# A change to a kernel

A Trainium2 kernel in raw Bass. Each change is traced through the code before it is run; then its result is given, and at the end why.

## The inputs

From the reference program:

~~~python
D_MODEL = 1024
BATCH = 1
SEQ = 256
DEPTH = 2
HEAD_DIM = 64
N_ATTN_HEADS = 8
N_KV_HEADS = 2
GQA_GROUP = N_ATTN_HEADS // N_KV_HEADS
ATTN_WIDTH = N_ATTN_HEADS * HEAD_DIM
KV_WIDTH = N_KV_HEADS * HEAD_DIM
ROPE_DIM = HEAD_DIM // 4
ROPE_THETA = 500000.0
DILATED_PATTERNS = ((128, 1), (512, 4), (2048, 16))
ATTN_BLOCK = 128
SSM_HEAD_DIM = 64
SSM_HEADS = 16
SSM_INNER = SSM_HEADS * SSM_HEAD_DIM
SSM_GROUPS = 2
D_STATE = 128
CONV_WIDTH = 4
CHUNK = 128
CONV_CH = SSM_INNER + 2 * SSM_GROUPS * D_STATE
MIX_WIDTH = ATTN_WIDTH + SSM_INNER
Q_END = ATTN_WIDTH
K_END = Q_END + KV_WIDTH
V_END = K_END + KV_WIDTH
Z_END = V_END + SSM_INNER
XBC_END = Z_END + CONV_CH
IN_PROJ = XBC_END + SSM_HEADS
FFN_HIDDEN = ((8 * D_MODEL + 3 * 256 - 1) // (3 * 256)) * 256
EPS = 1e-5
DEPTH_2 = 4
N_HEADS = D_MODEL // HEAD_DIM
D_FF = 2816
NORM_EPS = 1e-6
N_MIXERS = 3
REL_BUCKETS = 32
REL_MAX_DIST = 1024
QBLK = 128
A_KV_HEADS = 2
A_WINDOW = 128
B_KV_GROUPS = 4
CMP_LEN = 32
def setup_inputs(seed=0):
    out = dict(first_inputs(seed))
    for name, value in second_inputs(seed + 1).items():
        if name != "x":
            out[name + "_2"] = value
    return out
def setup_inputs(seed=0):
    import zlib
    import numpy as np
    out = dict(_drawn_inputs(seed))
    spreads = {}
    factors = {}
    for name, (base, spread) in spreads.items():
        noise = np.random.default_rng([zlib.crc32(name.encode()), seed]).standard_normal(out[name].shape)
        drawn = base * np.exp(spread * noise) if base else spread * noise
        out[name] = __import__('jax').numpy.asarray(drawn.astype(out[name].dtype))
    for name, factor in factors.items():
        out[name] = (out[name] * factor).astype(out[name].dtype)
    return out
~~~

## The kernel

This version passes the check below. Parts that the changes do not touch are left out, as marked.

~~~python
import math
from contextlib import ExitStack
import numpy as np
import concourse.bass as bass
from concourse import mybir
F32 = mybir.dt.float32
F32R = mybir.dt.float32r
I32 = mybir.dt.int32
ALU = mybir.AluOpType
ACT = mybir.ActivationFunctionType
AX_X = mybir.AxisListType.X
P = 128
# ... lines 13 to 63 left out
    half = ROPE_DIM // 2
# ... lines 65 to 95 left out
    def __init__(self, kind, block=0, layer=0, half=0, j=0):
        self.kind, self.block, self.layer, self.half, self.j = kind, block, layer, half, j
def plan_stages():
    st = []
    for l in range(2):
        st.append(Stage("hybrid", layer=l))
# ... lines 102 to 108 left out
KINDS = {
    "hybrid": (14, 20, 4, 4),
    "A": (5, 9, 8, 8),
    "B": (15, 19, 16, 8),
    "C": (12, 16, 8, 8),
}
DUPS = {"hybrid": 2, "A": 2, "B": 2, "C": 0}
# ... lines 116 to 120 left out
OUT_SLOTS = {"hybrid": 6, "A": 4, "B": 4, "C": 4}
def build_block(nc, T, out, stages):
    a = b = mixers = units = pairs = proj = gains = dups = outs = pre = post = narrow = 0
    for k, s in enumerate(stages):
# ... lines 125 to 128 left out
        mixers += s.kind in KINDS
        narrow += s.kind in ("hybrid", "B")
        outs += s.kind != "final"
        pre += s.kind != "final"
        post += s.kind in ("A", "B", "C") or (s.kind == "ffn" and s.block == 2)
# ... lines 134 to 138 left out
        else:
            n = KINDS[s.kind]
            proj, a, units, pairs = proj + n[0] - (4 if s.kind == "B" else 0), a + n[1], units + n[2], pairs + n[3]
            gains += s.kind != "hybrid"
# ... lines 143 to 145 left out
    with ctx:
        def sb(name, shape, dt=F32):
            return ctx.enter_context(nc.sbuf_tensor(name, shape, dt))
        def sem(name):
            return ctx.enter_context(nc.semaphore(name))
# ... lines 151 to 153 left out
        xT_hi, xT_lo = xT[:, 0, :, :], xT[:, 1, :, :]
# ... lines 155 to 246 left out
        dtb, alog, dskip = (sm(32).rearrange("p (l h) -> p l h", l=2) for _ in range(3))
# ... lines 248 to 253 left out
        ones = sm(128)
        hid2, cmx, cden, gexp = shared[:, 0:128], shared[:, 128:160], shared[:, 160:192], shared[:, 192:288]
        rtab = sm(16)
        acc = ctx.enter_context(nc.psum_tensor("acc", [P, 4, 512], F32))
        gu = ctx.enter_context(nc.psum_tensor("gu", [P, 2, 512], F32))
        tp = ctx.enter_context(nc.psum_tensor("tp", [P, 2, 512], F32))
        accx = acc[:, :, :].rearrange("p (t h) n -> p t (h n)", t=NT)
        a_full = [sem("a_full0"), sem("a_full1")]
        b_full = [sem("b_full0"), sem("b_full1")]
        a_hi, a_lo, a_used = sem("a_hi"), sem("a_lo"), sem("a_used")
        b_hi, b_lo, b_used = sem("b_hi"), sem("b_lo"), sem("b_used")
        x_ready = [sem("x_ready0"), sem("x_ready1")]
        x_in = [sem("x_in0"), sem("x_in1")]
        late_loaded, loaded, rest_loaded, cols_ps, rows_ps = sem("late_loaded"), sem("loaded"), sem("rest_loaded"), sem("cols_ps"), sem("rows_ps")
        angles, setup_dve, setup_act, bias_row_ready = sem("angles"), sem("setup_dve"), sem("setup_act"), sem("bias_row_ready")
        scratch_out, spread_out, scratch_in = sem("scratch_out"), sem("spread_out"), sem("scratch_in")
        out_done, post_sq, post_part, post_sum = sem("out_done"), sem("post_sq"), sem("post_part"), sem("post_sum")
        sq_act, diag_ready, rb_ps, rb_ready, rstd_ready, rstdx_ready, rstdy_ready, rstdf_ready = sem("sq_act"), sem("diag_ready"), sem("rb_ps"), sem("rb_ready"), sem("rstd_ready"), sem("rstdx_ready"), sem("rstdy_ready"), sem("rstdf_ready")
        ssm_sq, yn_ready, yturned, yturn_hi, yturn_lo = sem("ssm_sq"), sem("yn_ready"), sem("yturned"), sem("yturn_hi"), sem("yturn_lo")
        turned, turn_hi, turn_lo, tile_lo, h_turned = sem("turned"), sem("turn_hi"), sem("turn_lo"), sem("tile_lo"), sem("h_turned")
        gate_done, hid_part, hid_scaled, hid_gate, hid_ready, hid_hi, hid_lo = sem("gate_done"), sem("hid_part"), sem("hid_scaled"), sem("hid_gate"), sem("hid_ready"), sem("hid_hi"), sem("hid_lo")
        gain_full = sem("gain_full")
# ... lines 276 to 281 stand in the diff
        rope_pe, rope_dve = sem("rope_pe"), sem("rope_dve")
        tap3, conved, silued = sem("tap3"), sem("conved"), sem("silued")
        x_turned, xdt_ready, bc_ps, bc_out = sem("x_turned"), sem("xdt_ready"), sem("bc_ps"), sem("bc_out")
        dt_neg, dt_exp, dt_one, dt_log, dt_done = sem("dt_neg"), sem("dt_exp"), sem("dt_one"), sem("dt_log"), sem("dt_done")
        row_in = [sem("row_in0"), sem("row_in1")]
        cs_ps, cs_out, decays, xdec_ready = sem("cs_ps"), sem("cs_out"), sem("decays"), sem("xdec_ready")
        row_out, row_stored, seg_ready, seg_exp, m_ready = sem("row_out"), sem("row_stored"), sem("seg_ready"), sem("seg_exp"), sem("m_ready")
        state_ps, state_out, ydiag_ps, yoff_ps, y_added = sem("state_ps"), sem("state_out"), sem("ydiag_ps"), sem("yoff_ps"), sem("y_added")
        y_ready = sem("y_ready")
        zsh_clear, zsh_full, w2_full = sem("zsh_clear"), sem("zsh_full"), sem("w2_full")
        z_ready, z_hi, z_lo = sem("z_ready"), sem("z_hi"), sem("z_lo")
        cmp_hid, hid_turned, hid_out, hid_rep = sem("cmp_hid"), sem("hid_turned"), sem("hid_out"), sem("hid_rep")
        cmp_kv, ckv_out, vcb_clear = sem("cmp_kv"), sem("ckv_out"), sem("vcb_clear")
        cmp_rows, cmp_rows_out = sem("cmp_rows"), sem("cmp_rows_out")
        cmp_s, cmp_sub, cmp_exp, cmp_p = sem("cmp_s"), sem("cmp_sub"), sem("cmp_exp"), sem("cmp_p")
        cmp_pt, cmp_pt_out = sem("cmp_pt"), sem("cmp_pt_out")
        final_sq, xg_ready = sem("final_sq"), sem("xg_ready")
        stored = sem("stored")
# ... lines 300 to 302 left out
        def slot_sources(s, i):
            w_in = {"hybrid": "w_in", "A": "a_w_in_2", "B": "b_w_in_2", "C": "c_w_in_2"}[s.kind]
            w_out = {"hybrid": "w_out", "A": "a_w_out_2", "B": "b_w_out_2", "C": "c_w_out_2"}[s.kind]
            l = s.layer if s.kind == "hybrid" else s.j if s.kind == "A" else 0
            n_proj = KINDS[s.kind][0]
            n_all = KINDS[s.kind][1]
            n_out = OUT_SLOTS[s.kind]
            if s.kind == "B" and B_SLOTS[min(i, 14)][0] == "w1":
# ... lines 311 to 320 left out
        def proj_columns(s, i):
            if s.kind == "hybrid":
# ... lines 323 to 325 left out
            if s.kind == "B":
# ... lines 327 to 334 left out
        def proj_no(s, i):
            return s.proj0 + i - (4 if s.kind == "B" and i > 7 else 0)
        def slot_words(s, i):
            return proj_columns(s, i)[1] if i < KINDS[s.kind][0] else 256
        def a_view(buf, n):
            return buf[:, n % 2, :].rearrange("p (k n) -> p k n", k=8)
        def stage_slot(n):
            for s in stages:
                if s.kind != "final" and s.a0 <= n < s.a0 + (FT if s.kind == "ffn" else KINDS[s.kind][1]):
                    return s, n - s.a0
            return None, 0
        def hi_slot_a(act, n, width=256, par=None):
            par = n % 2 if par is None else par
            act.wait_ge(a_full[par], fills(n, par, 32))
# ... lines 349 to 375 left out
        turn_others = [gu[:, 0, :], gu[:, 1, :], tp[:, 0, :], tp[:, 1, :]]
# ... lines 377 to 402 left out
        def pre_col(s):
            if s.kind == "hybrid":
                return lambda kt: col(1, 8 * s.layer + kt)
            if after_final(s):
                return lambda kt: col(1, 88 + kt)
            if s.kind == "ffn" and s.block == 1:
                return lambda kt: col(1, 16 + 8 * s.layer + kt)
            which = 2 if s.kind != "ffn" else 4 * s.half
            r = (s.layer % 2) * 48 + which * 8
            return lambda kt: col(2 + s.layer // 2, r + kt)
        def eps_of(s):
            return EPS1 if s.kind == "hybrid" or (s.kind == "ffn" and s.block == 1) or s.kind == "final" else EPS2
        def post_gain(s):
            return T["norm_g_2"][s.layer, 3 if s.kind != "ffn" else 1 + 4 * s.half]
        def after_final(s):
            return s.k > 0 and stages[s.k - 1].kind == "final"
        def wait_x(eng, s, t, h):
            if after_final(s):
                eng.wait_ge(x_ready[t], 2 * (s.k - 2) + h + 1)
            elif s.k:
# ... lines 423 to 435 stand in the diff
                for h in range(2):
                    act.wait_ge(turned, 4 * s.pre + 2 * t + h + 1)
                    if t == 0 and h == 0 and s.k == 0:
                        act.wait_ge(setup_dve, 1)
                    for kt in range(4 * h, 4 * h + 4):
                        nc.scalar.activation(xT_hi[:, kt, t * P:(t + 1) * P], turn_bank[:, t, h, kt % 4, :],
                                             ACT.Copy, scale=col(kt)).then_inc(turn_hi, 1)
                if s.k == 0 and t == 0:
                    hi_slot_a(act, 0)
                if s.kind == "ffn" and t == 0:
                    nc.scalar.activation(silu_sink, mhalf[:, 0:1], ACT.Silu)
            if s.kind == "ffn" and stages[s.k - 1].kind in KINDS:
                hi_slot_a(act, s.a0 + 1)
            for t in range(NT):
                square_x(act, s, t)
            if s.k == 0:
                hi_slot_a(act, 1)
# ... lines 453 to 465 left out
        def pre_dve(dve, s):
            col = pre_col(s)
            for h in range(2):
                dve.wait_ge(turn_hi, 16 * s.pre + 8 + 4 * h + 4)
                for kt in range(4 * h, 4 * h + 4):
                    ins = nc.vector.scalar_tensor_tensor(by_t(xT_lo[:, kt, :]), turn_bank[:, :, h, kt % 4, :],
                                                         col(kt), by_t(xT_hi[:, kt, :].bitcast(F32)), ALU.mult, ALU.subtract)
# ... lines 473 to 475 left out
        def diag_dve(dve, s):
            dve.wait_ge(rstdx_ready, 2 * s.pre + 2)
            if s.kind == "B":
# ... lines 479 to 482 left out
        def pre_tiles_dve(dve, s):
            col = pre_col(s)
            for t in range(NT):
                c = slice(t * P, (t + 1) * P)
                for h in range(2):
                    dve.wait_ge(turn_hi, 16 * s.pre + 8 * t + 4 * h + 4)
                    for kt in range(4 * h, 4 * h + 4):
                        ins = nc.vector.scalar_tensor_tensor(xT_lo[:, kt, c], turn_bank[:, t, h, kt % 4, :], col(kt),
                                                             xT_hi[:, kt, c].bitcast(F32), ALU.mult, ALU.subtract)
# ... lines 492 to 494 left out
        def rows_pe(pe, s):
            pe.wait_ge(diag_ready, s.pre + 1)
            for t in range(NT):
                mm = nc.tensor.matmul(acc[:, 0, t * P:(t + 1) * P], ones, diag[:, t, :], start=True, stop=True)
            mm.then_inc(rb_ps, 1)
        def added_norm(s):
            return not (s.kind == "hybrid" or (s.kind == "ffn" and s.block == 1))
        def wait_out(eng, s, t, c):
# ... lines 503 to 506 left out
            else:
                eng.wait_ge(a_used, s.a0 + KINDS[s.kind][1])
# ... lines 509 to 546 left out
        def first_products(pe, s, target, w_hi, w_lo):
            for part in range(3):
                if part == 1:
                    pe.wait_ge(a_lo, s.a0 + 1)
                for q in range(2):
                    if part == 2:
                        pe.wait_ge(turn_lo, 2 * s.mix_no + q + 1)
                    for kt in range(4 * q, 4 * q + 4):
                        if part == 0:
                            pe.wait_ge(turn_hi, 16 * s.pre + 8 + kt + 1)
                        for e in range(2):
                            w = (w_lo if part == 1 else w_hi)[:, kt, e * P:(e + 1) * P]
                            o, opens, closes = target(e, part)
                            mm = nc.tensor.matmul(o, w, (xT_lo if part == 2 else xT_hi)[:, kt, :],
                                                  start=(opens and part == 0 and kt == 0), stop=(closes and part == 2 and kt == KT - 1))
            return mm
        def first_tile_pe(pe, s):
            w_hi, w_lo = a_view(hi_a, s.a0), a_view(lo_a, s.a0)
            def high_x(t):
                for kt in range(KT):
                    pe.wait_ge(turn_hi, 16 * s.pre + 8 * t + kt + 1)
                    for k, w in enumerate((w_hi, w_lo)):
                        nc.tensor.matmul(gu[:, 0, t * 256:(t + 1) * 256], xT_hi[:, kt, t * P:(t + 1) * P], w[:, kt, :],
                                         start=(t == 0 and kt == 0 and k == 0), stop=False)
            def low_x(t):
                for kt in range(KT):
                    if kt % 4 == 0:
                        pe.wait_ge(tile_lo, 4 * s.ffn_no + 2 * t + kt // 4 + 1)
                    mm = nc.tensor.matmul(gu[:, 0, t * 256:(t + 1) * 256], xT_lo[:, kt, t * P:(t + 1) * P], w_hi[:, kt, :],
# ... lines 576 to 586 left out
        def turn_h_pe(pe, s):
            pe.wait_ge(hid_ready, s.b0 + 1)
            for t in range(NT):
                mm = nc.tensor.transpose(gu[:, 1, t * P:(t + 1) * P], hh32[:, 0, t * P:(t + 1) * P], ident)
            mm.then_inc(h_turned, 1)
        def ffn_in_pe(pe, s, n, m, pa, pm, second=False):
# ... lines 593 to 595 left out
            w_hi, w_lo = a_view(hi_a, pa), a_view(lo_a, pa)
            banks = (gu, tp)[pm]
            for e in range(2):
                for kt in range(KT):
                    nc.tensor.matmul(banks[:, e, :], w_hi[:, kt, e * P:(e + 1) * P], xT[:, :, kt, :], start=(kt == 0), stop=False)
# ... lines 601 to 605 left out
                for kt in range(KT):
                    mm = nc.tensor.matmul(banks[:, e, 0:256], w_lo[:, kt, e * P:(e + 1) * P], xT_hi[:, kt, :], start=False,
                                          stop=(kt == KT - 1))
            mm.then_inc(a_used, 1)
        def last_in_pe(pe, s):
# ... lines 611 to 613 left out
            w_hi, w_lo = a_view(hi_a, n), a_view(lo_a, n)
            for e in range(2):
                o, half = tp[:, e, 0:256], slice(e * P, (e + 1) * P)
                for kt in range(KT):
                    nc.tensor.matmul(o, w_hi[:, kt, half], xT_hi[:, kt, :], start=(kt == 0), stop=False)
                    nc.tensor.matmul(o, w_hi[:, kt, half], xT_lo[:, kt, :], start=False, stop=False)
                if e == 0:
                    pe.wait_ge(a_lo, n + 1)
                for kt in range(KT):
                    mm = nc.tensor.matmul(o, w_lo[:, kt, half], xT_hi[:, kt, :], start=False, stop=(kt == KT - 1))
                mm.then_inc(a_used if e else gate_done, 1)
        def down_pe(lhs_hi, lhs_lo, w_hi, w_lo, start, stop):
            for t in range(NT):
                for c in range(2):
                    for i, (l, w) in enumerate(((lhs_hi, w_hi), (lhs_hi, w_lo), (lhs_lo, w_hi))):
# ... lines 629 to 673 left out
        def ffn_tile_act(act, n, m, pa, pm, tail, ffn_no):
# ... lines 675 to 677 left out
            nc.scalar.activation(parts[:, pm, :, :], (gu, tp)[pm][:, :, 256:512], ACT.Copy).then_inc(hid_part, 1)
# ... lines 679 to 689 left out
        def first_tile_act(act, s):
            n, m = s.a0, s.b0
            act.wait_ge(a_used, n + 1)
            for t in range(NT):
                act.wait_ge(rstdx_ready, 2 * s.pre + t + 1)
                ins = nc.scalar.activation(sg[:, 0, t * P:(t + 1) * P], gu[:, 0, token_halves(t)[0]], ACT.Silu,
# ... lines 696 to 701 left out
            nc.scalar.activation(h_hi[:, 0, :], gu[:, 1, 0:256], ACT.Copy).then_inc(hid_hi, 1)
            rows_act(act, s)
            hi_slot_b(act, m + 1, 1)
        def first_tile_dve(dve, s):
# ... lines 706 to 710 left out
            up = gu[:, 0, :].rearrange("p (t e f) -> p t e f", t=NT, e=2)[:, :, 1, :]
# ... lines 712 to 716 left out
            nc.vector.tensor_tensor(h_lo[:, 0, :], gu[:, 1, 0:256], h_hi[:, 0, :].bitcast(F32), ALU.subtract).then_inc(hid_lo, 1)
# ... lines 718 to 729 left out
        def ffn_tile_dve(dve, n, m, pa, pm, tail, ffn_no):
            banks = (gu, tp)[pm]
# ... lines 732 to 748 left out
        def ffn_last_dve(dve, n, m, ffn_no, more_a):
            dve.wait_ge(gate_done, m // FT + 1)
            nc.vector.tensor_tensor(gs[:, 1, :], tp[:, 0, 0:256], rb, ALU.mult).then_inc(hid_scaled, 1)
# ... lines 752 to 756 left out
            nc.vector.tensor_tensor(hh32[:, 1, :], sg[:, 1, :], tp[:, 1, 0:256], ALU.mult).then_inc(hid_ready, 1)
# ... lines 758 to 781 left out
        def ffn_sync(sp, s):
# ... lines 783 to 790 left out
            def tile(n, m, j, pa, pm):
# ... lines 792 to 794 left out
                sp.dma_start(dst[:, :, 0:P], gate[:, :, bass.ds(j * P, P)]).then_inc(a_full[pa], 16)
                sp.dma_start(dst[:, :, P:2 * P], up[:, :, bass.ds(j * P + up0, P)]).then_inc(a_full[pa], 16)
# ... lines 797 to 819 left out
        def mixer_sync(sp, s):
            if s.kind == "B":
# ... lines 822 to 825 left out
            for i in range(KINDS[s.kind][1]):
# ... lines 827 to 830 left out
                if s.kind == "B":
# ... lines 832 to 834 left out
                for k0, width, src in slot_sources(s, i):
                    sp.dma_start(a_view(raw_a, n)[:, k0:k0 + 4, 0:width], src).then_inc(a_full[n % 2], 16)
            if s.kind != "hybrid":
                load_gain(sp, s, post_gain(s))
        def proj_modes(s):
            return {"hybrid": [{"q": "f", "kv": "m", "xbc": "f", "dt": "n"}.get(kind, "t") for kind, _ in HY_SLOTS], "A": "fmfff",
                    "B": [{"g": "n", "v": "t", "w1": "w"}.get(kind, "f") for kind, _ in B_SLOTS], "C": "fft" * 4}[s.kind]
        def proj_pe(pe, s, i):
            n, p, mode, width = s.a0 + i, proj_no(s, i), proj_modes(s)[i], slot_words(s, i)
            bank = gu[:, p % 2, :]
            w_hi, w_lo = a_view(hi_a, n), a_view(lo_a, n)
# ... lines 846 to 852 left out
            if p >= 2:
                proj_done(pe, p - 2)
            if i == 0:
                pe.wait_ge(a_hi, n + 1)
                first_products(pe, s, lambda e, part: (bank[:, e * 256:(e + 1) * 256], e == 0, e == 1), w_hi, w_lo).then_inc(a_used, 1)
# ... lines 858 to 860 left out
            for low in range(2):
                if low:
                    pe.wait_ge(a_lo, n + 1)
                for j, job in enumerate(jobs):
                    o0, c0, w = job[1:4]
                    o = bank[:, o0:o0 + (256 if job[0] == "f" else w)]
                    for kt in range(KT):
                        wh, wl = w_hi[:, kt, c0:c0 + w], w_lo[:, kt, c0:c0 + w]
                        first, last = j == 0 and kt == 0, j == len(jobs) - 1 and kt == KT - 1
                        if job[0] == "f":
                            if low:
                                mm = nc.tensor.matmul(o, wl, xT_hi[:, kt, :], start=False, stop=last)
                            else:
                                nc.tensor.matmul(o, wh, xT_hi[:, kt, :], start=first, stop=False)
                                nc.tensor.matmul(o, wh, xT_lo[:, kt, :], start=False, stop=False)
                        else:
                            t = job[4]
                            xh, xl = xT_hi[:, kt, t * P:(t + 1) * P], xT_lo[:, kt, t * P:(t + 1) * P]
                            if low:
                                mm = nc.tensor.matmul(o, xh, wl, start=False, stop=last)
                            else:
                                nc.tensor.matmul(o, xh, wh, start=first, stop=False)
                                nc.tensor.matmul(o, xl, wh, start=False, stop=False)
            mm.then_inc(a_used, 1)
        def proj_done(eng, p):
            eng.wait_ge(proj_out[p % 2], p // 2 + 1)
        def evacuate(eng, s, i, copy):
            n, p = s.a0 + i, proj_no(s, i)
            eng.wait_ge(a_used, n + 1)
            copy(gu[:, p % 2, :]).then_inc(proj_out[p % 2], 1)
        def scaled(out, bank, rows=slice(0, P)):
# ... lines 892 to 894 left out
        def by_token(out, bank, func=ACT.Copy, factor=None):
# ... lines 896 to 898 left out
        def out_ready(pe, s, k):
            if s.kind == "hybrid" and k >= 4:
# ... lines 901 to 903 left out
        def last_out_pe(pe, s):
            r = OUT_SLOTS[s.kind] - 1
            n = s.a0 + KINDS[s.kind][0] + r
# ... lines 907 to 923 left out
        def unit(s, w):
            if s.kind == "hybrid":
# ... lines 926 to 930 left out
            if s.kind == "B":
# ... lines 932 to 935 left out
        def n_units(s):
            return KINDS[s.kind][2]
        def soft_max_dve(dve, s, k):
# ... lines 939 to 950 left out
            ins.then_inc(soft_ready, 1)
        def rden_dve(dve, s, w):
# ... lines 953 to 959 left out
            if s.kind == "B":
# ... lines 961 to 966 left out
        def normalise_pool(pool, s):
            for w in range(n_units(s)):
# ... lines 969 to 975 left out
                if s.kind == "hybrid" and w == 1:
# ... lines 977 to 1009 left out
        def scored(s, p):
            if s.kind == "hybrid":
                return (p - 8) // 2 if p in (8, 10, 12, 14) else None
            if s.kind == "B":
# ... lines 1014 to 1016 left out
        def unit_slots(s, w):
            r = w // 2
            if s.kind == "hybrid":
                return (), (1,)
            if s.kind == "B":
                return (B_SLOTS.index(("q", w // 4)), B_SLOTS.index(("k", w % 2))), (13, 14)
            if s.kind == "A":
                return ((r + 1 if r else 0), 1), (1,)
            return (3 * r, 3 * r + 1), (3 * r + 2,)
        turn_flat = tp[:, :, :].rearrange("p b c -> p (b c)")[:, 0:768]
        def score_banks(s, w):
            late = w > last_early(s)
            if s.kind == "hybrid":
                return acc[:, 0, :], acc[:, 1, :]
            return (gu[:, 0, :], gu[:, 1, :]) if late else (acc[:, 2 * (w % 2), :], acc[:, 2 * (w % 2) + 1, :])
        def last_early(s):
            return {"A": 4, "B": 5}.get(s.kind, n_units(s) - 1)
        def woven_scores_pe(pe, s, w):
            g = s.unit0 + w
# ... lines 1036 to 1045 stand in the diff
                pe.wait_ge(rope_dve, 3 * s.layer + 2 + w // 2)
                if w >= 1:
                    pe.wait_ge(soft_ready, g)
            elif w > last_early(s):
                proj_done(pe, proj_no(s, KINDS[s.kind][0] - 2))
                proj_done(pe, proj_no(s, KINDS[s.kind][0] - 1))
                pe.wait_ge(soft_ready, g)
            elif w >= 2:
                pe.wait_ge(soft_ready, g - 1)
            q = qT1 if s.kind == "hybrid" else qT2
            for t in (1, 0):
                for hh in range(2):
                    r = slice(64 * hh, 64 * hh + 64)
                    bank = score_banks(s, w)[hh][:, 128:384] if t else score_banks(s, w)[hh][:, 0:128]
                    mm = nc.tensor.matmul(bank, q[r, u, t * P:(t + 1) * P], kt[r, 0:(t + 1) * P], start=True, stop=True)
# ... lines 1061 to 1066 stand in the diff
            if s.kind == "B":
                pe.wait_ge(cmp_pt_out, 2)
                if w >= 3:
                    pe.wait_ge(o_lo, s.pair0 + (w - 1) // 2)
            elif w >= 1:
                pe.wait_ge(o_lo, s.pair0 + w)
            for hh in range(2):
                for t in range(NT):
                    nc.tensor.transpose(tp[:, 0, hh * 256 + t * P:hh * 256 + (t + 1) * P],
                                        probs[g % 3][:, hh, t * P:(t + 1) * P], ident)
            for hh in range(2):
                mm = nc.tensor.transpose(tp[:, 1, hh * P:(hh + 1) * P], probs[g % 3][:, hh, 256:384], ident)
            mm.then_inc(pt_whole, 1)
        def woven_values_pe(pe, s, w):
            g = s.unit0 + w
# ... lines 1082 to 1087 stand in the diff
                for t in range(NT):
                    for hh in range(2):
                        c, r = unit(s, j)[3][1 + hh], slice(64 * hh, 64 * hh + 64)
                        cols_t = slice(512 + hh * P, 512 + (hh + 1) * P) if t else slice(hh * 256, (hh + 1) * 256)
                        mm = nc.tensor.matmul(tp[r, 1, 256 + t * P:512], v[:, t, c:c + HD], probs_t[:, cols_t],
                                              start=(j == pair[0] and t == 0), stop=(t == 1 and s.kind != "B"))
            if s.kind == "B":
                u = w // 2
                q = slice(64 * (u % 2), 64 * (u % 2) + 64)
                mm = nc.tensor.matmul(tp[:, 1, 256:512], vcb[q, u // 2, :, :], pcT[q, u // 2, :], start=False, stop=True)
            mm.then_inc(o_ready, 1)
        def middle_pe(pe, s, p):
            if scored(s, p - 3) is not None and s.kind != "B":
                woven_values_pe(pe, s, scored(s, p - 3))
            if scored(s, p) is not None:
                woven_scores_pe(pe, s, scored(s, p))
            if s.kind == "hybrid":
                ssm_middle_pe(pe, s, p)
        def end_pe(pe, s, p):
            if scored(s, p - 2) is not None:
                woven_turn_pe(pe, s, scored(s, p - 2))
            if s.kind == "hybrid":
                ssm_end_pe(pe, s, p)
            if s.kind == "B":
# ... lines 1112 to 1114 left out
        def narrow_proj_pe(pe, s, i):
            n, p, width = s.a0 + i, proj_no(s, i), slot_words(s, i)
            o = gu[0:width, p % 2, 0:256]
            w_hi, w_lo = a_view(hi_a, n), a_view(lo_a, n)
            pe.wait_ge(a_lo, n + 1)
            proj_done(pe, p - 2)
            for e in range(2):
                for kt in range(4 * e, 4 * e + 4):
                    if kt == 4 * e + 2:
                        middle_pe(pe, s, 2 * i + e)
                    wh, wl = w_hi[:, kt, 0:width], w_lo[:, kt, 0:width]
                    nc.tensor.matmul(o, wh, xT_hi[:, kt, :], start=(kt == 0), stop=False)
                    nc.tensor.matmul(o, wh, xT_lo[:, kt, :], start=False, stop=False)
                    mm = nc.tensor.matmul(o, wl, xT_hi[:, kt, :], start=False, stop=(kt == KT - 1))
                if e == 1:
                    mm.then_inc(a_used, 1)
                end_pe(pe, s, 2 * i + e)
        def narrow_copy_act(act, s, i, staged):
            width = slot_words(s, i)
            act.wait_ge(a_used, s.a0 + i + 1)
            nc.scalar.activation(staged[0:width, :], gu[0:width, proj_no(s, i) % 2, 0:256], ACT.Copy).then_inc(narrow_out, 1)
        def narrow_turned_bank(s, i):
            width = slot_words(s, i)
            return gu[:, proj_no(s, i) % 2, 256:256 + 2 * width].rearrange("p (t c) -> p t c", t=NT)
        def narrow_turn_pe(pe, s, i, staged):
            width = slot_words(s, i)
            pe.wait_ge(narrow_out, s.narrow + 1)
            for t in range(NT):
                mm = nc.tensor.transpose(narrow_turned_bank(s, i)[:, t, :], staged[0:width, t * P:(t + 1) * P],
                                         ident[0:width, 0:width])
            mm.then_inc(narrow_turned, 1)
        def narrow_evac_act(act, s, i, copy):
            act.wait_ge(narrow_turned, s.narrow + 1)
            copy(narrow_turned_bank(s, i)).then_inc(proj_out[proj_no(s, i) % 2], 1)
        def woven_proj_pe(pe, s, i):
            n, p, mode, width = s.a0 + i, proj_no(s, i), proj_modes(s)[i], slot_words(s, i)
            bank = gu[:, p % 2, :]
            w_hi, w_lo = a_view(hi_a, n)[:, :, 0:width], a_view(lo_a, n)[:, :, 0:width]
            pe.wait_ge(a_hi, n + 1)
            proj_done(pe, p - 2)
            for e in range(2):
                o, half = bank[:, e * 256:e * 256 + width], slice(e * P, (e + 1) * P)
                for kt in range(KT):
                    if kt == 6:
                        middle_pe(pe, s, 2 * i + e)
                    if mode == "f":
                        wh = w_hi[:, kt, half]
                        nc.tensor.matmul(o, wh, xT_hi[:, kt, :], start=(kt == 0), stop=False)
                        nc.tensor.matmul(o, wh, xT_lo[:, kt, :], start=False, stop=False)
                    else:
                        nc.tensor.matmul(o, xT_hi[:, kt, half], w_hi[:, kt, :], start=(kt == 0), stop=False)
                        nc.tensor.matmul(o, xT_lo[:, kt, half], w_hi[:, kt, :], start=False, stop=False)
                if e == 0:
                    pe.wait_ge(a_lo, n + 1)
                for kt in range(KT):
                    if mode == "f":
                        mm = nc.tensor.matmul(o, w_lo[:, kt, half], xT_hi[:, kt, :], start=False, stop=(kt == KT - 1))
                    else:
                        mm = nc.tensor.matmul(o, xT_hi[:, kt, half], w_lo[:, kt, :], start=False, stop=(kt == KT - 1))
                if e == 1:
                    mm.then_inc(a_used, 1)
                end_pe(pe, s, 2 * i + e)
        def woven_out_pe(pe, s, r):
            i = KINDS[s.kind][0] + r
            n = s.a0 + i
            if s.kind == "hybrid" and r >= 2:
# ... lines 1181 to 1184 left out
            if r == 0 and s.kind == "hybrid":
                pe.wait_ge(y_added, 3 * s.layer + 2)
            elif r == 0:
                pe.wait_ge(soft_ready, s.unit0 + last_early(s) + 1)
            for e in range(2):
                out_slice_pe(pe, s, r, e, 2 * i + e)
        def out_slice_pe(pe, s, r, e, p):
            n = s.a0 + KINDS[s.kind][0] + r
            k = 2 * r + e
            for t in range(NT):
                if t:
                    middle_pe(pe, s, p)
                for c in range(2):
                    w = slice(e * D + c * 512, e * D + (c + 1) * 512)
                    l_hi, l_lo = oT_hi[:, k, t * P:(t + 1) * P], oT_lo[:, k, t * P:(t + 1) * P]
                    w_hi, w_lo = hi_a[:, n % 2, w], lo_a[:, n % 2, w]
                    nc.tensor.matmul(acc[:, 2 * t + c, :], l_hi, w_hi, start=(k == 0), stop=False)
                    nc.tensor.matmul(acc[:, 2 * t + c, :], l_hi, w_lo, start=False, stop=False)
                    mm = nc.tensor.matmul(acc[:, 2 * t + c, :], l_lo, w_hi, start=False, stop=False)
# ... lines 1204 to 1206 left out
        def ac_pe(pe, s):
            pre_pe(pe, s)
            n_proj = KINDS[s.kind][0]
# ... lines 1210 to 1219 left out
        def ac_act(act, s):
            evac = evac_A if s.kind == "A" else evac_C
            n_proj, n_all = KINDS[s.kind][0], KINDS[s.kind][1]
            pre_act(act, s)
            rows_act(act, s)
            for i in range(1, n_all):
                for h in range(2):
# ... lines 1227 to 1231 left out
                    if s.kind == "A" and p == 4:
                        proj_done(act, s.proj0 + 1)
# ... lines 1234 to 1245 left out
        def values_act(act, s, u):
            act.wait_ge(o_ready, s.pair0 + u + 1)
            nc.scalar.activation(oT_hi[:, u, :], tp[:, 1, 256:512], ACT.Copy).then_inc(o_hi, 1)
        def exp_act(act, s, w):
            g = s.unit0 + w
            b, prob = g % 2, probs[g % 3]
            act.wait_ge(soft_ready, g + 1)
# ... lines 1253 to 1260 left out
        def ac_dve(dve, s):
            evac = evac_A if s.kind == "A" else evac_C
            n_proj, n_all = KINDS[s.kind][0], KINDS[s.kind][1]
# ... lines 1264 to 1285 left out
        def values_dve(dve, s, u):
            dve.wait_ge(o_hi, s.pair0 + u + 1)
            nc.vector.tensor_tensor(oT_lo[:, u, :], tp[:, 1, 256:512], oT_hi[:, u, :].bitcast(F32),
                                    ALU.subtract).then_inc(o_lo, 1)
        def woven_soft_dve(dve, s, w):
# ... lines 1291 to 1293 left out
            at = 0 if s.kind == "hybrid" else 2 * (w % 2)
            scores = gu[:, :, 0:384] if late else acc[:, at:at + 2, 0:384]
# ... lines 1296 to 1320 left out
                a, b = (slice(0, 64), slice(64, 128)) if e == 0 else (slice(64, 128), slice(0, 64))
                tiles = slice(4 * r + e, 4 * r + 4, 2)
                sp.dma_start(kT2[b, tiles, :], kT2[a, tiles, :]).then_inc(done, 16)
        def copies_B(sp, s, i):
            if i == 4:
                proj_done(sp, s.proj0)
                sp.wait_ge(zsh_clear, 1)
                shift_rows(sp, 0)
            if i == 6:
                proj_done(sp, s.proj0 + 1)
                sp.wait_ge(z_ready, 1)
                shift_rows(sp, 1)
            if i == 14:
                proj_done(sp, proj_no(s, 11))
                copy_keys(sp, 0, k_dup)
            if i == 15:
                proj_done(sp, proj_no(s, 12))
                copy_keys(sp, 1, k_dup2)
# ... lines 1339 to 1344 stand in the diff
            for low in range(2):
                if low:
                    pe.wait_ge(a_lo, n + 1)
                for kk in range(8):
                    j = 8 * q + kk
                    c = slice(64 * (j % 4), 64 * (j % 4) + 64)
                    xh, xl = oT_hi[:, 4 * m + j // 4, c], oT_lo[:, 4 * m + j // 4, c]
                    wh, wl = a_view(hi_a, n)[:, kk, :], a_view(lo_a, n)[:, kk, :]
                    if low:
                        mm = nc.tensor.matmul(o, xh, wl, start=False, stop=(j == CJ - 1))
                    else:
                        nc.tensor.matmul(o, xh, wh, start=(j == 0), stop=False)
                        nc.tensor.matmul(o, xl, wh, start=False, stop=False)
            mm.then_inc(a_used, 1)
        def compress_pe(pe, s, p):
            if p == 17:
                hid_turn_pe(pe)
            if p == 18:
# ... lines 1363 to 1391 left out
        def cmp_scores_pe(pe, s):
            for kind, r in B_SLOTS:
                if kind == "q":
                    proj_done(pe, proj_no(s, B_SLOTS.index((kind, r))))
# ... lines 1396 to 1409 left out
        def cmp_turn_pe(pe):
            pe.wait_ge(cmp_p, 1)
            for g in range(BG):
                for t in range(NT):
                    mm = nc.tensor.transpose(tp[:, g // 2, 256 * (g % 2) + t * P:256 * (g % 2) + (t + 1) * P],
# ... lines 1415 to 1417 left out
        def b_pe(pe, s):
            pre_pe(pe, s)
            for i in range(KINDS["B"][0]):
# ... lines 1421 to 1428 left out
            for p in range(30, 45):
# ... lines 1430 to 1435 left out
                if k % 2 == 0:
                    pe.wait_ge(a_lo, s.a0 + KINDS["B"][0] + k // 2 + 1)
                if k == 0:
                    pe.wait_ge(soft_ready, s.unit0 + last_early(s) + 1)
# ... lines 1440 to 1449 left out
        def b_act(act, s):
            pre_act(act, s)
            rows_act(act, s)
            for p in b_steps():
# ... lines 1454 to 1469 left out
                if p in (12, 16):
                    m = (p - 12) // 4
                    act.wait_ge(a_used, s.a0 + p // 2)
                    nc.scalar.activation(hidt[0:64, m, :], tp[0:64, m, 0:256], ACT.Gelu_apprx_tanh).then_inc(cmp_hid, 1)
# ... lines 1474 to 1492 left out
                if p == 24:
                    act.wait_ge(cmp_sub, 1)
                    pv = pc.rearrange("p (a c) -> p a c", c=32)[:, :, 0:16]
                    nc.scalar.activation(pv, pv, ACT.Exp).then_inc(cmp_exp, 1)
                if p == 27:
                    for q in range(2):
                        act.wait_ge(cmp_pt, q + 1)
                        nc.scalar.activation(pcT[:, 2 * q:2 * q + 2, :], tp[:, q, :].rearrange("p (g t) -> p g t", g=2),
# ... lines 1501 to 1537 left out
        def compress_dve(dve, s, p):
# ... lines 1539 to 1563 left out
            if p == 24:
                proj_done(dve, proj_no(s, 10))
# ... lines 1566 to 1581 left out
        def cmp_soft_dve(dve):
# ... lines 1583 to 1596 left out
            ins.then_inc(cmp_sub, 1)
# ... lines 1598 to 1632 left out
        def rot_pe(pe, s, r):
            proj_done(pe, s.proj0 + r)
            if r == 2:
                pe.wait_ge(rope_dve, 3 * s.layer + 1)
# ... lines 1637 to 1645 left out
        def ssm_end_pe(pe, s, p):
            if p == 8:
                narrow_turn_pe(pe, s, 3, dt_cols)
            if p == 11:
                cumsum_pe(pe, s)
            if p == 20:
                bc_pe(pe, s)
            if p == 22:
                turn_x_pe(pe, s, 0, tp[:, 0:2, :])
            if p == 23:
                turn_x_pe(pe, s, 1, acc[:, 2:4, :])
            if p == 24:
                states_pe(pe, s)
            if p == 25:
                within_chunk_pe(pe, s, 0, acc[:, 0:2, :])
            if p == 27:
                within_chunk_pe(pe, s, 1, tp[:, 0:2, :])
# ... lines 1663 to 1670 stand in the diff
            for c in range(NT):
                mm = nc.tensor.matmul(acc[0:16, 3, c * P:(c + 1) * P], da[:, 16 * c:16 * c + 16], C("triu"), start=True, stop=True)
            mm.then_inc(cs_ps, 1)
        def bc_pe(pe, s):
            L = s.layer
            pe.wait_ge(silued, 6 * L + 2)
            pe.wait_ge(cs_out, L + 1)
            pe.wait_ge(row_out, L + 1)
            pe.wait_ge(soft_ready, s.unit0 + 4)
            for g in range(SSM_GROUPS):
                nc.tensor.transpose(acc[:, 2, g * P:(g + 1) * P], conv[:, 8 + g, 0:P], ident)
            for c in range(NT):
                for g in range(SSM_GROUPS):
                    mm = nc.tensor.matmul(acc[:, 3, (2 * c + g) * P:(2 * c + g + 1) * P], conv[:, 8 + g, c * P:(c + 1) * P],
                                          conv[:, 10 + g, c * P:(c + 1) * P], start=True, stop=True)
            mm.then_inc(bc_ps, 1)
        def turn_x_pe(pe, s, c, banks):
# ... lines 1688 to 1694 left out
        def states_pe(pe, s):
# ... lines 1696 to 1698 left out
            for g in range(SSM_GROUPS):
                mm = nc.tensor.matmul(tp[:, g, :], btok[:, g, :], xdec[:, g * 512:(g + 1) * 512], start=True, stop=True)
# ... lines 1701 to 1718 left out
        def hybrid_act(act, s):
# ... lines 1720 to 1722 left out
            for i in range(1, KINDS[s.kind][1]):
                for h in range(2):
# ... lines 1725 to 1737 left out
                    if p == 6:
                        act.wait_ge(rope_dve, 3 * L + 1)
# ... lines 1740 to 1774 left out
                    if p == 25:
                        act.wait_ge(state_ps, L + 1)
                        nc.scalar.activation(st0, tp[:, :, :].rearrange("p g n -> p (g n)"), ACT.Copy).then_inc(state_out, 1)
# ... lines 1778 to 1788 left out
        def tap_act(act, s, i, r):
            proj_done(act, s.proj0 + i)
# ... lines 1791 to 1814 left out
        def hybrid_dve(dve, s):
# ... lines 1816 to 1819 left out
            for i in range(1, KINDS[s.kind][1]):
                for h in range(2):
# ... lines 1822 to 1873 left out
                    if p == 28:
                        add_y_dve(dve, s, 1)
                        for j in range(10, 14):
                            proj_done(dve, s.proj0 + j)
# ... lines 1878 to 1890 left out
        def rope_dve_(dve, s, r):
# ... lines 1892 to 1905 left out
            ins.then_inc(rope_dve, 1)
# ... lines 1907 to 1931 left out
        def softplus_low_dve(dve, s):
            proj_done(dve, s.proj0 + HY_SLOTS.index(("dt", 0)))
# ... lines 1934 to 1972 left out
        def scale_x_dve(dve, s, c):
            L = s.layer
            dve.wait_ge(x_turned, 2 * L + c + 1)
            banks = (tp[:, 0:2, :] if c == 0 else acc[:, 2:4, :]).rearrange("p g n -> p (g n)")
# ... lines 1977 to 1982 left out
        def add_y_dve(dve, s, c):
            dve.wait_ge(ydiag_ps, 2 * s.layer + c + 1)
            banks = (acc[:, 0:2, :] if c == 0 else tp[:, 0:2, :]).rearrange("p g n -> p (g n)")
# ... lines 1986 to 2049 left out
            yield const[:, 0:P], T["constants"][:, 0:P]
            yield rows[0:16, 1, :], T["norm_mix"].rearrange("l (k c) -> (l k) c", c=P)
        def rest_loads():
            yield const[:, P:KEPT_COLS], T["constants"][:, P:KEPT_COLS]
            yield rows[16:32, 1, :], T["norm_ffn"].rearrange("l (k c) -> (l k) c", c=P)
            yield rows[32:48, 1, :], T["ssm_norm"].rearrange("l (k c) -> (l k) c", c=P)
            yield rows[48:80, 1, :], T["b_cmp_pos_2"][0].rearrange("m (j l) d -> (m j) (l d)", l=2)
            yield rows[80:88, 1, :], T["final_norm"].rearrange("(k c) -> k c", c=P)
            yield rows[0:96, 0, :], T["conv_w"].rearrange("l t (k c) -> (l t k) c", c=P)
            yield rows[96:120, 0, :], T["conv_b"].rearrange("l (k c) -> (l k) c", c=P)
            for i in range(2):
                yield rows[0:96, 2 + i, :], T["norm_g_2"][2 * i:2 * i + 2].rearrange("l g (k c) -> (l g k) c", c=P)
        def late_loads():
            yield setup_const, T["constants"][:, KEPT_COLS:CONST_COLS]
            yield posb.bitcast(I32), T["positions"][0].partition_broadcast(P)
            for dst, name in ((dtb, "dt_bias"), (alog, "a_log"), (dskip, "d_skip"), (sinks, "a_sinks_2")):
                yield dst, T[name].partition_broadcast(P)
            yield rtab[0:NBUCKET, :], T["rel_bias_2"]
# ... lines 2068 to 2073 stand in the diff
            pe.wait_ge(rest_loaded, 16 * REST_LOADS)
            for k, r in enumerate(ROWS):
                mm = nc.tensor.transpose(tp[:, 0, k * P:k * P + r], rows[0:r, k, :], ident[0:r, 0:r])
            mm.then_inc(cols_ps, 1)
        def bias_row_pe(pe):
            pe.wait_ge(late_loaded, 16 * LATE_LOADS)
# ... lines 2080 to 2086 stand in the diff
        def columns_dve(dve):
            dve.wait_ge(cols_ps, 2)
            for k, r in enumerate(ROWS):
                c = 16 if k == 1 else 0
                ins = nc.vector.tensor_copy(cols[:, k, c:r], tp[:, 0, k * P + c:k * P + r])
            ins.then_inc(setup_dve, 1)
            dve.drain()
        def angles_dve(dve):
            dve.wait_ge(late_loaded, 16 * LATE_LOADS)
            posf, ang = setup_t[:, 0, :], setup_t[:, 1, :]
            nc.vector.tensor_tensor(cols[:, 1, 88:96], cols[:, 1, 80:88], cols[:, 2, 0:8], ALU.mult)
            nc.vector.tensor_copy(posf, posb.bitcast(I32))
            nc.vector.tensor_scalar(nsinks, sinks, -1.0, None, ALU.mult)
            dve.drain()
            nc.vector.tensor_scalar(ang, posf, C("invf"), None, ALU.mult)
            dve.drain()
            two_pi = (6.28125, 0.0019340515136719, 1.2556659146e-6)
            nc.vector.tensor_scalar(setup_t[:, 3, :], ang, math.pi / 2, None, ALU.add)
# ... lines 2105 to 2116 left out
        def bias_row_dve(dve):
            dve.wait_ge(rows_ps, 1)
            nc.vector.memset(bias_row[0:NH, 384:640 - A_WINDOW], NEG)
            nc.vector.tensor_tensor(bias_row[0:NH, 0:384], tp[0:NH, 1, 0:384], C("future", NH), ALU.add)
# ... lines 2121 to 2130 left out
        def _(sp):
            for t in range(NT):
                sp.dma_start(x[:, t, :], T["x"][0, t * P:(t + 1) * P, :]).then_inc(x_in[t], 16)
            for s in stages:
                {"ffn": ffn_sync, "final": final_sync}.get(s.kind, mixer_sync)(sp, s)
# ... lines 2136 to 2142 left out
        def _(pool):
            for s in stages:
# ... lines 2145 to 2157 left out
                if s.kind in KINDS:
                    normalise_pool(pool, s)
                if s.kind == "hybrid":
# ... lines 2161 to 2169 left out
        def _(act):
# ... lines 2171 to 2174 left out
            for s in stages:
                if s.kind == "final":
                    continue
                {"ffn": ffn_act, "hybrid": hybrid_act, "B": b_act}.get(s.kind, ac_act)(act, s)
        @block.vector
        def _(dve):
            setup_dve_(dve)
            for s in stages:
                {"ffn": ffn_dve, "final": final_dve, "hybrid": hybrid_dve, "B": b_dve}.get(s.kind, ac_dve)(dve, s)
        @block.tensor
        def _(pe):
            setup_pe(pe)
            for s in stages:
# ... lines 2188 to 2190 left out
                {"ffn": ffn_pe, "hybrid": hybrid_pe, "B": b_pe}.get(s.kind, ac_pe)(pe, s)
# ... lines 2192 to 2205 left out
~~~

## The check

Each version is built for the chip and then run in the instruction-level simulator with its race detector on. The run must end, and the outputs must be finite and agree with the reference within bounds. A version can fail by a data race, a semaphore race, a deadlock, NaN or inf, wrong values, a read of memory that it has not written, or a refusal by the build. The simulator fills memory that was never written with NaN and refuses most reads of bytes that still belong to an earlier tile.

## Change 1, to the kernel above

~~~diff
--- before.py
+++ after.py
@@ -276,6 +276,7 @@
         proj_out = [sem("proj_out0"), sem("proj_out1")]
         k_dup, k_dup2 = sem("k_dup"), sem("k_dup2")
         narrow_out, narrow_turned = sem("narrow_out"), sem("narrow_turned")
+        ones_set = sem("ones_set")
         score_ready, soft_ready, exp_ready, rden_ready, prob_ready = sem("score_ready"), sem("soft_ready"), sem("exp_ready"), sem("rden_ready"), sem("prob_ready")
         pt_whole, pt_act = sem("pt_whole"), sem("pt_act")
         o_ready, o_hi, o_lo = sem("o_ready"), sem("o_hi"), sem("o_lo")
@@ -423,13 +424,22 @@
                 eng.wait_ge(x_ready[t], 2 * (s.k - 1) + h + 1)
             elif h == 0:
                 eng.wait_ge(x_in[t], 16)
+        def idle_products(n, o):
+            for _ in range(n):
+                nc.tensor.matmul(o, ones, ones, start=True, stop=True)
         def pre_pe(pe, s, tiles=range(NT)):
             for t in tiles:
+                if t and s.k and s.kind in KINDS:
+                    idle_products(4, gu[:, 1, 0:128])
                 for h in range(2):
                     wait_x(pe, s, t, h)
                     for kt in range(4 * h, 4 * h + 4):
                         mm = nc.tensor.transpose(turn_bank[:, t, h, kt % 4, :], x[:, t, kt * P:(kt + 1) * P], ident)
                     mm.then_inc(turned, 1)
+            if s.k == 0:
+                idle_products(16, gu[:, 1, 0:128])
+                pe.wait_ge(a_full[0], 32)
+                idle_products(12, gu[:, 1, 0:128])
         def pre_act(act, s):
             col = pre_col(s)
             for t in range(NT):
@@ -1036,10 +1046,11 @@
             u, _, kt, _, _ = unit(s, w)
             for i in unit_slots(s, w)[0]:
                 proj_done(pe, proj_no(s, i))
+            if s.kind == "B" and w == 0:
+                pe.wait_ge(cmp_sub, 1)
+                idle_products(8, acc[:, 0, 384:512])
             if DUPS[s.kind] and w == 0:
                 pe.wait_ge(k_dup, 16 * (s.dup0 + DUPS[s.kind]))
-            if s.kind == "B" and w == 0:
-                pe.wait_ge(cmp_sub, 1)
             if s.kind == "B" and w == 1:
                 pe.wait_ge(k_dup2, 32)
             if s.kind == "hybrid":
@@ -1061,6 +1072,8 @@
             mm.then_inc(score_ready, 1)
         def woven_turn_pe(pe, s, w):
             g = s.unit0 + w
+            if s.kind == "B" and w in (3, 15):
+                idle_products(8, acc[:, 0, 384:512] if w == 3 else gu[:, 0, 384:512])
             pe.wait_ge(prob_ready, g + 1)
             if g >= 1:
                 pe.wait_ge(pt_act, g)
@@ -1082,6 +1095,8 @@
             pair = (w - 1, w) if s.kind == "B" else (w,)
             for i in unit_slots(s, w)[1]:
                 proj_done(pe, proj_no(s, i))
+            if s.kind == "hybrid" and w in (0, 3):
+                idle_products(16 if w else 8, acc[:, 0, 384:512])
             pe.wait_ge(pt_act, g + 1)
             for j in pair:
                 v, probs_t = unit(s, j)[3][0], probT[:, (s.unit0 + j) % 2, :]
@@ -1339,6 +1354,8 @@
         def w1_pe(pe, s, i):
             m, q = B_SLOTS[i][1] // 2, B_SLOTS[i][1] % 2
             n = s.a0 + i
+            if q == 0:
+                idle_products(12, tp[:, 1, 256:384])
             pe.wait_ge(z_lo, m + 1)
             pe.wait_ge(a_hi, n + 1)
             o = tp[0:64, m, 0:256]
@@ -1663,8 +1680,9 @@
             if p == 30:
                 turn_y_pe(pe, s.layer)
         def cumsum_pe(pe, s):
+            pe.wait_ge(rope_dve, 3 * s.layer + 3)
+            idle_products(4, acc[:, 0, 384:512])
             pe.wait_ge(dt_done, s.layer + 1)
-            pe.wait_ge(rope_dve, 3 * s.layer + 3)
             for c in range(NT):
                 nc.tensor.matmul(acc[:, 2, 16 * c:16 * c + 16], C("triu"), da[:, 16 * c:16 * c + 16], start=True, stop=True)
             nc.tensor.matmul(acc[:, 2, 32:48], ones, da[:, 0:16], start=True, stop=True)
@@ -2068,6 +2086,8 @@
         FIRST_LOADS, REST_LOADS, LATE_LOADS = 2, 9, 7
         ROWS = (120, 88, 96, 96)
         def setup_pe(pe):
+            pe.wait_ge(ones_set, 1)
+            idle_products(16, gu[:, 1, 0:128])
             pe.wait_ge(loaded, 16 * FIRST_LOADS)
             nc.tensor.transpose(tp[:, 1, 0:16], rows[0:16, 1, :], ident[0:16, 0:16]).then_inc(cols_ps, 1)
         def columns_pe(pe):
@@ -2080,7 +2100,7 @@
             nc.tensor.matmul(tp[0:NH, 1, 0:384], rtab[0:NBUCKET, :], C("bucket", NBUCKET), start=True, stop=True).then_inc(rows_ps, 1)
         def setup_dve_(dve):
             nc.vector.memset(mhalf, -0.5)
-            nc.vector.memset(ones, 1.0)
+            nc.vector.memset(ones, 1.0).then_inc(ones_set, 1)
             dve.wait_ge(cols_ps, 1)
             nc.vector.tensor_copy(cols[:, 1, 0:16], tp[:, 1, 0:16]).then_inc(setup_dve, 1)
             lo_slot_a(dve, 0)
~~~

### Trace

1. The diff, in order.
 - New semaphore `ones_set`.
 - New helper `idle_products(n, o)`: n matmuls of `ones` by `ones`, start and stop both set.
 - `pre_pe`: 4 products into `gu[:, 1, 0:128]` before tile 1 of later mixers. For `s.k == 0`, 16 products, a wait `a_full[0] >= 32`, then 12 products.
 - `woven_scores_pe`, B, w=0: `cmp_sub` wait moved before `k_dup`; 8 products into `acc[:, 0, 384:512]`.
 - `woven_turn_pe`, B, w=3 and w=15: 8 products into acc bank 0 or gu bank 0, before the `prob_ready` wait.
 - `woven_values_pe`, hybrid, w=0 (8) and w=3 (16): acc bank 0.
 - `w1_pe`, q=0: 12 products into `tp[:, 1, 256:384]`.
 - `cumsum_pe`: waits swapped, 4 products into acc bank 0 between them.
 - `setup_pe`: wait `ones_set >= 1`, then 16 products into gu bank 1. `setup_dve_`: the `ones` memset increments it.

2. Who writes `ones`? `nc.vector.memset(ones, 1.0).then_inc(ones_set, 1)` does, and PE waits for 1 before its first product. The operand is 128 by 128, and each output is 128 columns (512 bytes) inside one 2 KiB bank. `rows_pe` already uses `ones` as the stationary operand. DVE reaches the memset before its first wait, so there is no cycle. This closes.

3. `pre_pe` at k=0. Can the wait on `a_full[0]` hang? Slot 0 is the first SP load. The activation queue waits on the same two completions through `hi_slot_a(act, 0)`. Slot 2 adds 32 more to this semaphore later, and the wait is a lower bound. The SP lines that gate slot 2 are left out, but reuse of `raw_a` has to follow slot 0's consumption. Gu bank 1 is next used by projection 1, by PE itself. No fault is visible.

4. `pre_pe` in later mixers. Is gu bank 1 still read from the previous ffn? The last ffn tile uses tp (`last_in_pe`), and the gu tile before it must be evacuated before its hidden rows are multiplied down. PE has passed those waits and `x_ready[0]`. `turn_bank` spans four banks by t and h, which only `acc` offers, so the transposes sit elsewhere. This closes as far as the printed lines go.

5. `w1_pe`. A product with start set clears the written bits of tp bank 1 in all four quadrants. For m=0 the open group that follows is in tp bank 0. For m=1, q=0 precedes the group's first matmul (`start=(j == 0)`), and q=1 adds no idle product. The Gelu of m=0 reads tp bank 0. No sum is lost.

6. B, w=0 scores. `cmp_sub` now comes first, so compression scores have been read before the bank is written. Both waits still precede the scores. This closes.

7. Hybrid values, w=0. `scored` gives scores at p = 8, 10, 12, 14 for w = 0, 1, 2, 3, and `middle_pe` runs values at p+3. So values(0) run at p=11, after scores(1) at p=10. For the hybrid, `score_banks` returns `acc[:, 0, :], acc[:, 1, :]` for every w. DVE's soft(1) reads `acc[:, at:at + 2, 0:384]` with `at = 0`, which is acc banks 0 and 1. The idle product at p=11 writes columns 384:512 of bank 0 in all four quadrants. Bytes are disjoint, but the bank is the same. The Trainium skill's PSUM page states that a TensorE write and a VectorE read of one bank and quadrant collide even at disjoint columns.

8. Is soft(1) finished by then? PE waits between scores(1) and this product: at the end of p=10, turn(0) waits `prob_ready >= g+1` for g of unit 0 and any `pt_act` of an earlier unit. `proj_done` for slot 1 is long past. The wait on soft(1)'s own signal is `soft_ready >= g` in scores(2), at p=12, later. `prob_ready` of unit 0 needs only unit 0's max, exp and denominator. It covers soft(1) only if DVE issues rden(0) after soft(1). The body of `hybrid_dve` that fixes this is left out; with units two steps apart, rden(0) would naturally precede soft(1). The `pt_act` wait follows the product, so it does not help, and it too concerns unit 0.

9. `cumsum_pe`, end of p=11: four products into acc bank 0 after `rope_dve >= 3L+3`. Soft(1) is again the possible reader. Formerly this function wrote only acc banks 2 and 3, so rope completion and dt sufficed. The rope wait proves soft(1) only if the third rope follows it on DVE, an order in left-out lines.

10. Hybrid values, w=3, p=17. Scores(3) came at p=14, and turn(3) at the end of p=16 waited for `prob_ready` of unit 3, which follows soft(3). No later scores exist. This one is ordered.

11. B, turn(3). `score_banks` puts even early units in acc banks 0 and 1, odd ones in 2 and 3. The turn is at p+2 of its scores. The B branch of `scored` is left out; sixteen units over these steps suggest one unit per step. Then scores(4) and scores(5) have been issued before turn(3). Scores(5) wait `soft_ready >= g - 1`, with g = unit0+5, so unit0+4: soft 0 to 3 only. Soft(4), which reads acc bank 0, is not covered. Turn(2) waited for unit 2's probabilities, which reaches at most soft(3) if DVE runs rden one unit behind. The `prob_ready` wait of unit 3 stands after the product. The same question as in step 7 arises.

12. B, turn(15) writes gu bank 0, read by soft(15). Turn(14) waited for `prob_ready` of unit 14. If rden(14) follows soft(15) on DVE, this is ordered; otherwise not.

13. Weighing. None of the products feeds a result, and no open group is seen to lose its bits, so wrong values and NaN are unlikely. No wait closes a cycle. The exposed point is acc bank 0 while DVE may still read the next unit's scores: hybrid values(0) first, then `cumsum_pe`, then B turn(3). The printed waits order none of these; only left-out DVE order could. The forecast is a PSUM bank conflict, with real uncertainty from those lines.

Verdict before the run: it fails with a data race (chance of passing: 42 in 100).

### Result

The version failed with a data race.

~~~text
PsumBankConflict: PSUM bank conflict (core 0): DVE READ(acc) and the earlier PE WRITE(acc) both use PSUM bank 0, partitions 0-31, and nothing orders them: the earlier instruction is PE instruction #364 and engine DVE is only synchronized with PE instructions through #333.
Prior Instruction I-8131 :  PE Matmult wait:S[proj_out1]>=1 out=[dt.float32@acc_set+384:[[2048, 128], [1, 128]]] in=[dt.float32@small_set+663:[[807, 128], [1, 128]], dt.float32@small_set+663:[[807, 128], [1, 128]]] start_tensor_calc=True stop_tensor_calc=True tile_size=(128, 128) tile_position=(0, 0) 
Current Instruction I-4827 : DVE TensorScalarPtr wait:S[score_ready]>=2 out=[dt.float32@arena_set+16128:[[18432, 128], [1, 768]]] in=[dt.float32@acc_set:[[2048, 128], [512, 2], [1, 384]], 0.125, dt.float32@const_set+640:[[1090, 128], [0, 2], [1, 384]]] op0=AluOpType.mult reverse0=False op1=AluOpType.add reverse1=False apply_transpose=False is_tensor_scalar_addr=False is_scalar_tensor_tensor=True is_tensor_tensor_scan=False negate_second_output=False 
~~~

## Trying a fix

Step 7 found it: PE #364, waiting on `proj_out1`, is the hybrid values(0) product into acc bank 0; DVE's `score_ready>=2` read is soft(1). PE needs `soft_ready >= g + 2` first, which also covers step 9. Steps 11 and 12 need matching waits.

~~~diff
--- before.py
+++ after.py
@@ -1074,4 +1074,5 @@
             g = s.unit0 + w
             if s.kind == "B" and w in (3, 15):
+                pe.wait_ge(soft_ready, g + (2 if w == 3 else 1))
                 idle_products(8, acc[:, 0, 384:512] if w == 3 else gu[:, 0, 384:512])
             pe.wait_ge(prob_ready, g + 1)
@@ -1097,4 +1098,5 @@
                 proj_done(pe, proj_no(s, i))
             if s.kind == "hybrid" and w in (0, 3):
+                pe.wait_ge(soft_ready, g + (1 if w else 2))
                 idle_products(16 if w else 8, acc[:, 0, 384:512])
             pe.wait_ge(pt_act, g + 1)
~~~

Soft(1) must signal before PE writes acc bank 0, and `cumsum_pe` follows on the same queue before scores(2). The message knows DVE only through #333, so soft(1) needs nothing that PE issues later. The B wait at w=3 counts soft(4); scores(4) likely precede it, but a left-out step order could make it hang. Other idle products may still meet hidden readers in gu or tp. Chance of passing: 76 in 100.

The patched version passed the check.

The run confirms that the values(0) wait cures the reported conflict; the patched version was not run on a chip. It gives up the overlap of those products with soft(1), and with soft(4) and soft(15) in B. The hybrid wait at w = 3 asks for nothing that `prob_ready` in turn(3) had not already implied. No run tested the B waits alone, so their need is unproven, and the w = 3 one rests on a guess at B's steps, as its forecast says.

## Why change 1 failed

The deciding rule comes from the message and from the PSUM page of the Trainium skill: a TensorE write and a VectorE read of one bank and quadrant collide even at disjoint columns. If they overlap, a chip raises `PSUM_COLLISION` and the read mostly returns wrong scores, so a chip would be harmed. Before the change, in the printed lines, PE's next write to the scores' banks was scores(2), behind `pe.wait_ge(soft_ready, g)`.

The trace in hindsight. The forecast was right, and step 7 decided it. Step 8's doubt is settled: no left-out wait orders soft(1) before the product. Its list of PE's waits omits the `pe.wait_ge(a_lo, n + 1)` that `woven_proj_pe` places between its two middles; by the message that wait, if slot 5 runs through this function, does not cover soft(1) either. False is step 3's "Slot 0 is the first SP load": the two `sp.dma_start(x[:, t, :], ...)` loads come first, which changes nothing. Step 4 leaned on left-out evacuations; step 6 on the left-out lines that read the compression scores before `cmp_sub`; steps 8, 9, 11 and 12 on left-out DVE order, and step 11 also guessed the spacing of B's units. Step 5 tested tp bank 1 for lost sums and left its possible readers untested. The possible races of steps 9, 11 and 12 were never shown by a run: in the patched version the values(0) wait also stands ahead of the cumsum products, and turn(3) and turn(15) wait on `soft_ready` first.

To carry over. When filler matmuls are added in spare columns of a PSUM bank, find every read or write by another engine of that bank in the quadrants that the filler writes, whatever its columns. Each must be ordered against the filler, directly or through other waits: either finished before the filler starts, or started only after the filler is done. A wait that comes with a later group of scores does not order an earlier filler.
